# A change to a kernel

A Trainium2 kernel in raw Bass. Each change is traced through the code before it is run; then its result is given, and at the end why.

## The inputs

From the reference program:

~~~python
D_MODEL = 1024
BATCH = 1
SEQ = 1024
DEPTH = 2
GRID_W = 64
CTX_LEN = 256
ATT_HEADS = 8
ATT_KV_HEADS = 2
ATT_HEAD_DIM = 64
ATT_WIDTH = ATT_HEADS * ATT_HEAD_DIM
KV_WIDTH = ATT_KV_HEADS * ATT_HEAD_DIM
WINDOW = 128
BLOCK = 128
ROPE_BASE = 10000.0
M_HEADS = 4
M_HEAD_DIM = 128
M_WIDTH = M_HEADS * M_HEAD_DIM
CONV_K = 5
CHUNK = 128
N_DIR = 2
MIX_WIDTH = ATT_WIDTH + M_WIDTH
EPS = 1e-6
SPLIT_SIZES = (ATT_WIDTH, KV_WIDTH, KV_WIDTH, ATT_WIDTH, M_WIDTH, M_WIDTH, M_WIDTH, M_WIDTH, M_WIDTH, N_DIR * M_HEADS, N_DIR * M_HEADS)
IN_COLS = 2 * ATT_WIDTH + 2 * KV_WIDTH + 5 * M_WIDTH + 2 * N_DIR * M_HEADS
DEPTH_2 = 1
MIX_WIDTH_2 = D_MODEL
N_MIXERS = 4
GROUP_WIDTH = MIX_WIDTH_2 // N_MIXERS
ATT_HEADS_2 = 4
ATT_VDIM = GROUP_WIDTH // ATT_HEADS_2
ATT_QK = ATT_VDIM // 2
Q_BLOCK = 128
CONV_WIDTH = 31
CONV_GROUPS = 4
FNET_GROUPS = 4
SGU_CHUNK = 128
SGU_GROUPS = 4
D_FF = 4 * D_MODEL
A_COLS = 3 * GROUP_WIDTH
B_COLS = 2 * GROUP_WIDTH
C_COLS = GROUP_WIDTH
def setup_inputs(seed=0):
    out = dict(first_inputs(seed))
    for name, value in second_inputs(seed + 1).items():
        if name != "x":
            out[name + "_2"] = value
    return out
def setup_inputs(seed=0):
    import zlib
    import numpy as np
    out = dict(_drawn_inputs(seed))
    spreads = {}
    factors = {'norm_g': 4.315, 'conv_b': 24.695, 'sink': 8.0, 'head_g': 5.747}
    for name, (base, spread) in spreads.items():
        noise = np.random.default_rng([zlib.crc32(name.encode()), seed]).standard_normal(out[name].shape)
        drawn = base * np.exp(spread * noise) if base else spread * noise
        out[name] = __import__('jax').numpy.asarray(drawn.astype(out[name].dtype))
    for name, factor in factors.items():
        out[name] = (out[name] * factor).astype(out[name].dtype)
    return out
~~~

## The kernel

This version passes the check below. Parts that the changes do not touch are left out, as marked.

~~~python
from contextlib import ExitStack
import numpy as np
import concourse.bass as bass
from concourse import mybir
F32 = mybir.dt.float32
BF16 = mybir.dt.bfloat16
F16 = mybir.dt.float16
F32R = mybir.dt.float32r
ACT = mybir.ActivationFunctionType
ALU = mybir.AluOpType
AX_X = mybir.AxisListType.X
P = 128
D_MODEL = 1024
KT = D_MODEL // P
SEQ, CTX = 1024, 256
NX, NC = SEQ // P, CTX // P
NTOK = SEQ + CTX
NTILE = NX + NC
DEPTH = 2
HEADS, KV, DH = 8, 2, 64
# ... lines 21 to 25 left out
WIN = 3 * P
NKEY = WIN + CTX
# ... lines 28 to 40 left out
class Chain:
    def __init__(self, sem):
        self.sem, self.base, self.n = sem, 0, 0
    def start(self, base):
        self.base, self.n = base, 0
    def __call__(self, eng, ins):
        ins.then_inc(self.sem, 1)
        self.n += 1
        eng.wait_ge(self.sem, self.base + self.n)
def host_constants():
# ... lines 51 to 100 left out
    rows, four = np.arange(P)[:, None, None], np.arange(4)[None, :, None]
# ... lines 102 to 113 left out
def host_layout(inputs):
    f = np.float32
    def rows(w):
        return w.reshape(w.shape[0] // P, P, w.shape[1]).transpose(1, 0, 2)
# ... lines 118 to 120 left out
    def spread(v):
        return np.broadcast_to(v[None], (P,) + v.shape)
# ... lines 123 to 134 left out
    o["conv_w"] = cols(i["conv_w"]).transpose(0, 1, 3, 2)
    gate = np.zeros((36, DEPTH, 2), f)
    for d in range(2):
        for n in range(2):
# ... lines 139 to 157 stand in the diff
    blocks = (np.concatenate([hg[:, 0:P], ha[:, 0:P], hg[:, P:], ha[:, P:]], 1), np.concatenate([hc, hv], 1),
              np.concatenate([hu, hvv], 1), np.concatenate([hq, hk], 1))
    o["w_in2"] = np.stack([rows(b) for b in blocks])
    o["w_out2"] = np.stack([rows(b) for b in np.split(two["w_out"], 2, 1)])
    o["w_up"] = np.stack([rows(b) for b in np.split(two["w_up"], D_FF // FG, 1)])
    o["w_down"] = np.stack([rows(b) for b in np.split(two["w_down"], D_FF // FG, 0)])
    o["lam"] = spread(np.stack([two[n] for n in ("lam_q1", "lam_k1", "lam_q2", "lam_k2")]))
    o["subln_g"] = np.tile(two["subln_g"], 2)[:, None]
    o["norm1_g"], o["norm2_g"], o["final_g2"] = cols(two["norm1_g"]), cols(two["norm2_g"]), spread(i["final_g_2"])
# ... lines 167 to 179 left out
def build(nc, A, out):
    with ExitStack() as ctx:
        def sb(name, shape, dt=F32):
            return ctx.enter_context(nc.sbuf_tensor(f"{name}_sb", shape, dt))
        ident = sb("ident", [P, P])
# ... lines 185 to 188 left out
        ident_bf = sb("ident_bf", [P, P], BF16)
# ... lines 190 to 200 left out
        sink = sb("sink", [P, DEPTH, HEADS])
# ... lines 202 to 209 left out
        lsum = sb("lsum", [P, 2, HEADS])
# ... lines 211 to 213 left out
        recip = sb("recip", [P, 2, HEADS])
# ... lines 215 to 218 left out
        XH, XL, V_TM, TW, TS = 0, 10240, 20480, 22016, 38400
        QT, KR, CST, ROWS, TRIG, ROPE, ACC = 26112, 31232, 33920, 36504, 39064, 41112, 42904
# ... lines 221 to 226 left out
        def part(at, *shape):
            n = int(np.prod(shape))
            assert at + n <= ARENA, (at, shape)
            return shaped(arena[:, at:at + n], shape)
        def rounded(name, at, *shape):
            n = int(np.prod(shape))
            assert at + n <= ARENA, (at, shape)
            return shaped(nc.alloc_sbuf_tensor_at(f"{name}_sb", [P, n], F32R, offset=arena_at + 4 * at)[:, :], shape)
# ... lines 235 to 240 left out
        v_tm = part(V_TM, NTILE + 2, P)
# ... lines 242 to 257 left out
        q_t = part(QT, 4, NTILE, P)
# ... lines 259 to 265 left out
        acc = part(ACC, 1292)
        mqk_st = [part(ACC + 1292 + NTOK * u, NTOK) for u in range(2)]
        row_hl = [rounded(f"row_hl{n}", ROWS + NTOK * n, NTOK) for n in range(2)]
# ... lines 269 to 280 stand in the diff
        dec_y = [part(XL + 6152 + 512 * d, MH, P) for d in range(2)]
        p_t = [part(XL + 7176 + 512 * d, MH, P) for d in range(2)]
        q_w = [part(XL + 8200 + 512 * d, MH, P) for d in range(2)]
        k_w = [part(XL + 9224 + 512 * d, MH, P) for d in range(2)]
        qk_ring = [[part(TW + 2048 * d + 1024 * u, 2 * MH, P) for u in range(2)] for d in range(2)]
        mv_ring = [[part(CST + 384 + 1032 * d + 516 * u, MH, MD + 1) for u in range(2)] for d in range(2)]
        w_out = part(QT, KT, D_MODEL)
        mix_st = [part(XL + 5120 + 1024 * u, KT, P) for u in range(2)]
# ... lines 289 to 297 left out
        gate, gate_c, final_g = part(ACC, D_MODEL), part(ACC + 1024, D_MODEL), part(ACC + 1024, D_MODEL)
        sq_junk = part(ROWS, D_MODEL)
        sq_last = part(ROWS + 1024, D_MODEL)
        ps = ctx.enter_context(nc.psum_tensor("ps", [P, 8, 512], F32))
# ... lines 302 to 386 left out
        def first_block_layer(l, block, sems):
            def sem(name):
                sems.append(nc.alloc_semaphore(name=f"{name}_{l}"))
                return sems[-1]
            def sem_per_layer(name):
                return {l: sem(name)}
# ... lines 393 to 405 left out
            ada_own = ada_sems("own", 4) if l == 0 else None
            ada_after = ada_sems("after", 2) if l < DEPTH - 1 else None
# ... lines 408 to 415 left out
            pads = sem_per_layer("pads")
# ... lines 417 to 420 left out
            ft_trig, ft_mm, ft_ev, ft_rot, ft_rope_a, ft_rope, ft_conv, ft_silu = [sem_per_layer(n) for n in (
                "ft_trig", "ft_mm", "ft_ev", "ft_rot", "ft_rope_a", "ft_rope", "ft_conv", "ft_silu")]
            ft_rotfree = sem_per_layer("ft_rotfree")
            ft_az_st = sem_per_slot("ft_az_st")
            ft_chain = {l: Chain(sem("ft_chain"))}
            g_abs, g_ln, g_rows, g_exp, g_tr, g_cols = [sem_per_layer(n) for n in (
                "g_abs", "g_ln", "g_rows", "g_exp", "g_tr", "g_cols")]
            g_chain = {l: Chain(sem("g_chain"))}
            g_act_chain = {l: Chain(sem("g_act_chain"))}
            a_mask = sem_per_layer("a_mask")
# ... lines 431 to 438 stand in the diff
                "m_s", "m_k", "m_m", "m_w", "m_y", "m_d", "m_kw", "m_qs", "m_p", "m_num", "m_del", "m_c", "m_h", "m_init")]
            m_chain = {l: Chain(sem("m_chain"))}
            m_inv = sem_per_layer("m_inv")
            m_sel_ld, m_zero, m_high, m_rows = sem("m_sel_ld"), sem("m_zero"), sem("m_high"), sem("m_rows")
            p_w, p_fg = sem_per_layer("p_w"), sem_per_layer("p_fg")
            p_x, p_o, p_z, p_store = [sem_per_slot(n) for n in ("p_x", "p_o", "p_z", "p_store")]
            p_sig, p_sum, p_hg, p_sq, p_ms, p_rs, p_hn, p_hz, p_tr, p_ev, p_att, p_mm, p_gated, p_new = [sem_per_layer(n) for n in (
                "p_sig", "p_sum", "p_hg", "p_sq", "p_ms", "p_rs", "p_hn", "p_hz", "p_tr", "p_ev", "p_att", "p_mm", "p_gated", "p_new")]
            f_sq, f_ms, f_rs, f_x = [sem(n) for n in ("f_sq", "f_ms", "f_rs", "f_x")] if l == DEPTH - 1 else 4 * [None]
            def query_blocks(eng, body):
                nt = layer_tiles(l)
                for b in range(2):
                    body(b, b, WIN, WIN)
                with eng.Fori(1, NX // 2 - 1) as i:
                    for u in range(2):
                        body(2 * i + u, u, WIN, WIN)
                for b in range(NX - 2, nt):
                    body(b, b % 2, WIN if b < NX else 0, None if b == nt - 1 else WIN if b + 1 < NX else 0)
            def turned(n_win):
                return (2, 3) if n_win else (1, 1)
            def tm_products():
                made = []
                for b in range(4):
                    for t in range(NTILE if b >= 2 else layer_tiles(l)):
                        made.append((b, t))
# ... lines 464 to 475 left out
            def _(sp):
# ... lines 477 to 479 left out
                def load_main(of, s, bufs, k):
# ... lines 481 to 483 left out
                    sp.dma_start(bufs[k % n], A["w_ada"][of, k][:, 0:2 * D_MODEL]).then_inc(s["ld"][k % n], 16)
                def load_gate(of, s, bufs, k):
                    sp.wait_ge(s["use"], KT + max(0, k - 1))
                    sp.dma_start(bufs[k % 2], A["w_ada"][of, k][:, 2 * D_MODEL:]).then_inc(s["ld"][k % 2], 16)
# ... lines 488 to 503 left out
                def norm_tm(l):
# ... lines 505 to 518 left out
                    for i, (b, t) in enumerate(made):
# ... lines 520 to 524 left out
                        if t == 0 and b == 3:
                            sp.wait_ge(tm_mm, i)
                            for n in (1, 2):
                                sp.dma_start(ft_raw[n % 2], A["w_ft"][l, n - 1]).then_inc(ft_w[l][n % 2], 16)
# ... lines 529 to 532 left out
                def ft(l):
# ... lines 534 to 536 left out
                    for n in range(3, F_TILES):
                        sp.wait_ge(ft_mm[l], n - 1)
                        sp.dma_start(ft_raw[n % 2], A["w_ft"][l, n - 1]).then_inc(ft_w[l][n % 2], 16)
                def attention(l):
                    sp.wait_ge(ft_silu[l], 8)
                    sp.dma_start(wmask, A["wmask"].bitcast(BF16)).then_inc(a_mask[l], 16)
                    for u in range(2):
                        sp.wait_ge(ft_az_st[l][u], 16 * 2)
                    def load_az(b, u):
                        sp.dma_start(az_st[u], az_dram[l][:, :, b, :].rearrange("j p n -> p j n")).then_inc(a_az[l][u], 16)
# ... lines 547 to 550 left out
                    with sp.Fori(0, NX // 2 - 1) as i:
                        for u in range(2):
                            sp.wait_ge(a_out[l], 2 * i + u + 1)
                            load_az(2 * i + u + 2, u)
                    if l < DEPTH - 1:
                        for t in range(NX, NTILE):
                            sp.wait_ge(a_out[l], t - 1)
                            load_az(t, t % 2)
                def mlstm(l):
# ... lines 560 to 564 left out
                    def step(j, tiles, outputs, next_tile, next_outputs):
# ... lines 566 to 571 left out
                        if j == 1:
                            sp.wait_ge(a_out[l], nt)
                            sp.dma_start(w_out, A["w_out"][l]).then_inc(p_w[l], 16)
                    mlstm_steps(step, nt > NX)
                def output(l):
                    nt = layer_tiles(l)
                    if l == DEPTH - 1:
                        sp.dma_start(final_g, A["final_g"]).then_inc(p_fg[l], 16)
# ... lines 580 to 630 left out
            def _(pe):
# ... lines 632 to 708 left out
                def ft(l):
# ... lines 710 to 749 left out
                    for n, row in enumerate((row_a, row_w, row_b)):
                        for t in range(NTILE):
                            mm = pe.transpose(ps[:, n, 36 * t:36 * t + 36], row[:, t * P:(t + 1) * P], ident[0:36, 0:36])
# ... lines 753 to 755 left out
                    mm.then_inc(g_tr[l], 1)
                def attention(l):
                    pe.wait_ge(g_cols[l], 4)
# ... lines 759 to 778 stand in the diff
                        n = 0
                        for bank, tiles, copied, done in zip((4, 5), turned(n_win), (a_t_dve, a_t_act), (a_t, a_t2)):
                            if not isinstance(s, int) or s > 0:
                                pe.wait_ge(copied[l], s)
                            for at in range(tiles):
# ... lines 784 to 806 stand in the diff
                        for h in range(HEADS):
                            turn(s0 + h, h, n_win)
                            if h + 2 < HEADS:
                                scores(s0 + h + 2, b, u, h + 2, n_win)
# ... lines 811 to 830 stand in the diff
                    pe.wait_ge(m_init[l], 1)
                    pe.wait_ge(m_high, 3)
                    pe.wait_ge(m_rows, 2)
# ... lines 834 to 961 left out
            def _(dve):
                def bcast(col, n):
                    return col.unsqueeze(2).to_broadcast([col.shape[0], col.shape[1], n])
                def setup():
# ... lines 966 to 969 left out
                    dve.tensor_copy(ident_bf[:, :], ident[:, :]).then_inc(setup_dve, 1)
                    dve.tensor_scalar(neg_sink[:, :, :], sink[:, :, :], -1.0, None, ALU.mult).then_inc(setup_dve, 1)
                def rows_of(s, of, rows, bias, bank):
                    dve.memset(rows, 0.0).then_inc(s["row"], 1)
# ... lines 974 to 976 left out
                    for j in range(4):
                        at = slice(32 * j, 32 * j + 2)
                        dve.tensor_tensor(rows[at, :], ps[at, bank, :], bias[at, 0, :], ALU.add).then_inc(s["row"], 1)
                def columns_of(s, of, bank):
# ... lines 981 to 986 left out
                    dve.scalar_tensor_tensor(out=mod_scale[:, :, :], in0=mod[:, :, KT:2 * KT], scalar=1.0,
                                             in1=norm_g[:, of, :].unsqueeze(1).to_broadcast([P, 2, KT]), op0=ALU.add, op1=ALU.mult).then_inc(s["mod"], 1)
# ... lines 989 to 994 left out
                def scale_rows(t):
                    c = t % 8
                    dve.wait_ge(nt_sq, t + 1)
                    dve.tensor_scalar(stat[:, 1, c:c + 1], stat[:, 0, c:c + 1], 1.0 / D_MODEL, EPS, ALU.mult, ALU.add).then_inc(nt_ms, 1)
                    dve.wait_ge(nt_rs, t + 1)
                    dve.tensor_scalar(xt[t % 3], xt[t % 3], stat[:, 2, c:c + 1], None, ALU.mult).then_inc(nt_xs, 1)
                def low_tm(b):
                    dve.wait_ge(tm_w_hi, b + 1)
                    dve.tensor_tensor(tm_lo[b], tm_raw[b], tm_hi[b].bitcast(F32), ALU.subtract).then_inc(tm_w_lo, 1)
# ... lines 1004 to 1011 left out
                def norm_tm(l):
# ... lines 1013 to 1086 left out
                    dve.memset(v_tm[:, NX + 1, :], 0.0).then_inc(pads[l], 1)
# ... lines 1088 to 1103 left out
                def low_ft(n):
                    u = n % 2
                    dve.wait_ge(ft_w_hi, n)
                    dve.tensor_tensor(ft_lo[u], ft_raw[u], ft_hi[u].bitcast(F32), ALU.subtract).then_inc(ft_w_lo, 1)
# ... lines 1108 to 1212 left out
                def attention(l):
                    ch, fin = a_chain[l], a_fin[l]
                    def head_max(s, u, h, n_win):
                        dve.wait_ge(a_s[l], s + 1)
                        r = h % 2
                        at = ps_flat[:, 1024 * r + P:1024 * r + P + NKEY] if n_win else ps[:, 2 * r + 1, 0:CTX]
                        ch.start(s)
# ... lines 1220 to 1239 stand in the diff
                        later = not isinstance(b, int) or b > 0
# ... lines 1241 to 1248 stand in the diff
                                head_max(s0 + h + 2, 1 - u, h + 2 - HEADS, next_win)
                            if h == HEADS - 3:
# ... lines 1251 to 1261 stand in the diff
                        dve.wait_ge(m_high, n + 1)
                        dve.tensor_tensor(row_hl[n][64:100, :], (row_m, row_i)[n], row_hl[n][0:36, :].bitcast(F32), ALU.subtract).then_inc(m_rows, 1)
                    def rows(g):
                        return slice(g * DH, (g + 1) * DH)
                    def split_keys(g):
                        own, other, at = rows(g), rows(1 - g), slice(P + g * NTOK, P + (g + 1) * NTOK)
                        dve.tensor_copy(k_hi[other, at], k_raw[own, at])
                        dve.wait_ge(a_kh[l], g + 1)
                        dve.tensor_tensor(k_lo[other, at], k_raw[own, at], k_hi[own, at].bitcast(F32), ALU.subtract).then_inc(a_kl[l], 1)
# ... lines 1271 to 1299 stand in the diff
                    dve.memset(c_state, 0.0).then_inc(m_init[l], 1)
                    def before(n, d, tile):
                        c = n - 2 * (NTILE - nt)
# ... lines 1303 to 1323 left out
                    def denominators(n, d, tile):
# ... lines 1325 to 1332 left out
                        dve.reciprocal(den[:, d, 3, :], den[:, d, 2, :]).then_inc(m_inv[l], 1)
# ... lines 1334 to 1356 left out
                def output(l):
                    nt = layer_tiles(l)
                    def heads_norm(t, u):
# ... lines 1360 to 1367 left out
                        dve.tensor_tensor(h_n.rearrange("p (h v) -> p h v", h=MH), h_g[u].rearrange("p (h v) -> p h v", h=MH),
                                          bcast(stat[:, 2, 0:MH], MD), ALU.mult).then_inc(p_hn[l], 1)
                    def residual(t, u, gate):
# ... lines 1371 to 1379 left out
                        if l == DEPTH - 1:
                            dve.wait_ge(f_sq, t + 1)
                            dve.tensor_scalar(stat[:, 1, 4:5], stat[:, 0, 4:5], 1.0 / D_MODEL, EPS, ALU.mult, ALU.add).then_inc(f_ms, 1)
# ... lines 1383 to 1407 left out
            def _(act):
# ... lines 1409 to 1412 left out
                def high_tm(b):
                    act.wait_ge(tm_w[b], 16)
                    act.activation(tm_hi[b], tm_raw[b], ACT.Copy).then_inc(tm_w_hi, 1)
                def high_ft(n):
                    u = n % 2
                    act.wait_ge(ft_w[l][u], 16 * ((n + 1) // 2))
                    act.activation(ft_hi[u], ft_raw[u], ACT.Copy).then_inc(ft_w_hi, 1)
                def norm_tm(l):
# ... lines 1421 to 1425 left out
                    def keep(t):
                        act.wait_ge(nt_tr, t + 1)
                        act.activation(x_hat[:, 0:4, t, :], ps[:, 2 * (t % 2), :].rearrange("p (k n) -> p k n", k=4), ACT.Copy).then_inc(nt_ev_act, 1)
                    def high(p):
                        act.wait_ge(nt_mod, p + 1)
                        act.activation(xn_hi[:, :, 2 * p:2 * p + 2, :].rearrange("p k t n -> p k (t n)"), xm[p % 2], ACT.Copy).then_inc(nt_hi, 1)
# ... lines 1432 to 1488 left out
                def ft(l):
# ... lines 1490 to 1492 left out
                    act.activation(row_b, ps_flat[64:100, 0:NTOK], ACT.Copy).then_inc(ft_ev[l], 1)
                    def raw(r, n, u, ntok):
# ... lines 1495 to 1497 left out
                        act.activation(cst[u][:, 0:ntok], ps_flat[:, 1536 * u:1536 * u + ntok], ACT.Copy).then_inc(ft_ev[l], 1)
# ... lines 1499 to 1525 left out
                    def taps_in(c, u, ntok):
# ... lines 1527 to 1531 left out
                        act.activation(cst[u][:, 2:2 + SEQ], ps_flat[:, 1536 * u:1536 * u + SEQ], ACT.Copy).then_inc(ft_ev[l], 1)
# ... lines 1533 to 1550 left out
                def attention(l):
                    def exps(s, u, h, n_win):
                        act.wait_ge(a_nm[l], s + 1)
                        r, n = h % 2, n_win + CTX
                        at = ps_flat[:, 1024 * r + P:1024 * r + P + NKEY] if n_win else ps[:, 2 * r + 1, 0:CTX]
                        act.activation(prob[r][:, 0:n], at, ACT.Exp, bias=neg_max[:, u, h:h + 1], scale=DH ** -0.5,
                                       accum_out=lsum[:, u, h:h + 1]).then_inc(a_e[l], 1)
                    def query_block(b, u, n_win, next_win):
                        s0 = HEADS * b
# ... lines 1560 to 1566 stand in the diff
                            elif next_win is not None:
                                exps(s0 + h + 2, 1 - u, h + 2 - HEADS, next_win)
                            if h == HEADS - 2:
                                act.wait_ge(a_sink[l], b + 1)
                                act.activation(sink_e[:, u, :], sink_e[:, u, :], ACT.Exp).then_inc(a_sink_e[l], 1)
                    act.wait_ge(ft_silu[l], 8)
                    for g in range(KV):
                        own, at = slice(g * DH, (g + 1) * DH), slice(P + g * NTOK, P + (g + 1) * NTOK)
                        act.activation(k_hi[own, at], k_raw[own, at], ACT.Copy).then_inc(a_kh[l], 1)
                    exps(0, 0, 0, WIN)
                    exps(1, 0, 1, WIN)
                    query_blocks(act, query_block)
                def mlstm(l):
                    nt = layer_tiles(l)
                    def weigh_keys(n, d, tile):
                        act.wait_ge(m_k[l], n + 1)
                        if not isinstance(n, int) or n >= 2:
                            act.wait_ge(m_del[l], n - 1)
                        w_col = cols[:, 1].rearrange("p t r -> p (t r)")
                        for h in range(MH):
                            ins = act.activation(k_w[d][:, h, :], ps[:, 3, h * P:(h + 1) * P], ACT.Copy,
# ... lines 1588 to 1593 left out
                    def divide(n, d, tile):
                        act.wait_ge(m_inv[l], n - 2 * (NTILE - nt) + 1)
                        for h in range(MH):
                            num = ps[:, 4 + h // 2, (MD + 1) * (h % 2):(MD + 1) * (h % 2) + MD]
                            ins = act.activation(h_dir[d][:, tile, h * MD:(h + 1) * MD], num, ACT.Copy, scale=den[:, d, 3, h:h + 1])
                        ins.then_inc(m_h[l], 1)
# ... lines 1600 to 1663 left out
            def _(pool):
# ... lines 1665 to 1671 left out
                def ft(l):
# ... lines 1673 to 1680 left out
                    rope(0, N_K, 1)
                    rope(1, N_Q, 0)
                    rope(2, N_Q + 1, 1)
# ... lines 1684 to 1706 stand in the diff
                        pool.wait_ge(a_qh[l], 2 * b + 2)
                        if b == 6:
                            pool.wait_ge(m_sel_ld, 16)
                            pool.tensor_copy(sel_hl[0:100, :, :], sel_raw[0:100, :, :]).then_inc(m_high, 1)
                            pool.wait_ge(m_high, 3)
                        elif b % 2 == 0:
                            zeros = v_tm[32:64, 0:1, :].to_broadcast([32, NTILE, P])
# ... lines 1714 to 1718 left out
                def output(l):
# ... lines 1720 to 1726 left out
                    def attended(t, u):
                        pool.wait_ge(p_mm[l], t - 1)
                        pool.tensor_copy(mix_st[u][:, 0:4, :], att_t[:, :, t, :]).then_inc(p_att[l], 1)
                    def heads(t, u):
# ... lines 1731 to 1765 left out
        def second_block(number, block, sems):
            def sem(name):
                sems.append(nc.alloc_semaphore(name=f"{name}_{number}"))
# ... lines 1769 to 1825 left out
            def _(sp):
                def load_x(t, u):
                    if not isinstance(t, int) or t >= 2:
                        sp.wait_ge(x_ld[u], 8 * (t - u) if not isinstance(t, int) else 16 * (t // 2))
                    sp.dma_start(x_res[:, t, :], x_dram[DEPTH][t]).then_inc(x_ld[u], 16)
# ... lines 1831 to 1885 left out
            def _(pe):
# ... lines 1887 to 1933 left out
                def attention():
                    pe.wait_ge(qk_ev, 4)
                    for n in range(8):
# ... lines 1937 to 1941 left out
                        rows = slice(32 * (n % 4), 32 * (n % 4) + 32)
# ... lines 1943 to 1971 left out
                    def values(s, b, h):
                        pe.wait_ge(d_t_act, s + 1)
                        if h == 0 and (not isinstance(b, int) or b > 0):
                            pe.wait_ge(d_o, b)
                        for n in range(NX):
                            mm = pe.matmul(ps[:, 6, DH * h:DH * (h + 1)], w_t[h % 2][:, n, :], v2_tm[:, n, DH * h:DH * (h + 1)],
                                           start=n == 0, stop=n == NX - 1)
                        mm.then_inc(d_pv, 1)
                    def turn_out(b):
                        pe.wait_ge(d_on, b + 1)
                        for j in range(2):
                            mm = pe.transpose(ps[:, 7, j * P:(j + 1) * P], o_tm[:, j * P:(j + 1) * P], ident[:, :])
                        mm.then_inc(d_att, 1)
                    def query_block(b, u):
                        last, first = isinstance(b, int) and b == NX - 1, isinstance(b, int) and b == 0
# ... lines 1987 to 2101 left out
                def mlp():
# ... lines 2103 to 2119 left out
                    def down(g, u, hi=w_down_hi, lo=w_down_lo):
                        pe.wait_ge(dn_lo, g + 1)
                        pe.wait_ge(h_low, FT * g + FT)
                        for t in range(NX):
                            for c in range(2):
# ... lines 2125 to 2127 left out
                                at, cols, rows = ps[:, 4 + (2 * t + c) % 4, :], slice(512 * c, 512 * (c + 1)), slice(t * P, (t + 1) * P)
# ... lines 2129 to 2150 left out
            def _(dve):
                def bcast(col, n):
                    return col.unsqueeze(2).to_broadcast([col.shape[0], col.shape[1], n])
# ... lines 2154 to 2197 left out
                def attention():
                    ch, fin = d_chain, d_fin
# ... lines 2200 to 2233 left out
                    def query_block(b, u):
                        for h in range(4):
                            s = 4 * b + h
                            last = isinstance(b, int) and b == NX - 1
# ... lines 2238 to 2360 left out
            def _(act):
# ... lines 2362 to 2441 left out
                def attention():
# ... lines 2443 to 2458 left out
                    def query_block(b, u):
                        for h in range(4):
                            s = 4 * b + h
                            last = isinstance(b, int) and b == NX - 1
# ... lines 2463 to 2634 left out
~~~

## The check

Each version is built for the chip and then run in the instruction-level simulator with its race detector on. The run must end, and the outputs must be finite and agree with the reference within bounds. A version can fail by a data race, a semaphore race, a deadlock, NaN or inf, wrong values, a read of memory that it has not written, or a refusal by the build. The simulator fills memory that was never written with NaN and refuses most reads of bytes that still belong to an earlier tile. The race detector takes semaphore waits and drains, with what follows from them, as order. Queue order serves between TensorE's matmuls and transposes, except in the row-tile case below; on another engine it does not order a compute instruction's write after an earlier compute instruction's read, whatever the distance. It also counts as data races, when nothing orders them, two engines on one PSUM bank and 32-partition quadrant, reads included; two matmuls from different row tiles of one tiling mode into one bank and quadrant; and two Pool instructions in which different Q7 cores both read or both write the same 16 partitions, the cores being counted from each operand's start partition. A wait on an engine's compute instruction covers its earlier compute instructions. Most reads of SBUF or PSUM bytes last written under another tensor's name are refused, padding included.

## Change 1, to the kernel above

~~~diff
--- before.py
+++ after.py
@@ -139,19 +139,22 @@
             at = 2 * MH * n + MH * d
             gate[32 * d:32 * d + MH, :, n] = i["gate_b"][:, at:at + MH].T
     o["gate_b"] = gate
-    o["sink"], o["final_g"] = spread(i["sink"]), spread(i["final_g"])
+    o["sink"] = spread(i["sink"].reshape(DEPTH, KV, HEADS // KV).transpose(0, 2, 1).reshape(DEPTH, HEADS))
+    o["final_g"] = spread(i["final_g"])
     cut = np.cumsum((HEADS * DH, KV * DH, KV * DH, HEADS * DH, MW, MW, MW, MW, MW, 2 * MH, 2 * MH))
     w_tm, w_ft = [[] for _ in TM_WIDTH], []
     for w in i["w_in"]:
         aq, ak, av, az, mq, mk, mv, mo, mz, mi, mf, _ = np.split(w, cut, 1)
         for kept, m in zip(w_tm, (mz, mo, mv[:, 0:3 * MD], np.concatenate([mv[:, 3 * MD:], av, mi, mf], 1))):
             kept.append(rows(m))
-        q = [np.concatenate([aq[:, DH * j:DH * (j + 1)], aq[:, DH * (j + 4):DH * (j + 5)]], 1) for j in range(4)]
-        w_ft.append(np.stack([rows(m) for m in [ak] + q + sum([np.split(m, 4, 1) for m in (az, mq, mk)], [])]))
+        q, z = [[np.concatenate([m[:, DH * j:DH * (j + 1)], m[:, DH * (j + 4):DH * (j + 5)]], 1) for j in range(4)] for m in (aq, az)]
+        w_ft.append(np.stack([rows(m) for m in [ak] + q + z + sum([np.split(m, 4, 1) for m in (mq, mk)], [])]))
     for b, kept in enumerate(w_tm):
         o[f"w_tm{b}"] = np.stack(kept)
     o["w_ft"] = np.stack(w_ft)
-    o["w_out"] = np.stack([rows(w) for w in i["w_out"]])
+    heads = i["w_out"][:, 0:HEADS * DH].reshape(DEPTH, KV, HEADS // KV, DH, D_MODEL).transpose(0, 2, 1, 3, 4)
+    paired = np.concatenate([heads.reshape(DEPTH, HEADS * DH, D_MODEL), i["w_out"][:, HEADS * DH:]], 1)
+    o["w_out"] = np.stack([rows(w) for w in paired])
     two = {k[:-2]: v[0] for k, v in i.items() if k.endswith("_2") and k != "final_g_2"}
     w = two["w_in"]
     hq, hk, hv, ha, hg, hc, hu, hvv = np.split(w, 8, 1)
@@ -269,12 +272,11 @@
         sel_raw, sel_hl = part(ROWS + 4 * NTOK, 2 * MH, P), rounded("sel_hl", ROWS + 4 * NTOK, 2 * MH, P)
         att_t = part(XH, 4, NTILE, P)
         prob = [part(XH + 5120 + NKEY * u, NKEY) for u in range(2)]
-        prob_t = [part(XH + 6400 + NKEY * u, NKEY // P, P) for u in range(2)]
-        q_hl = [rounded(f"q_hl{g}", XH + 7680 + 512 * g, 4, P) for g in range(KV)]
+        prob_t = [[part(XL + 3776 + NKEY * (2 * u + g), NKEY // P, P) for g in range(KV)] for u in range(2)]
+        q_hl = [[rounded(f"q_hl{u}{g}", XH + 6400 + 1024 * u + 512 * g, 4, P) for g in range(KV)] for u in range(2)]
         az_st = [part(XH + 8704 + 512 * u, 4, P) for u in range(2)]
         k_hi = rounded("k1_hi", XL, P + KV * NTOK)
         k_lo = rounded("k1_lo", KR, P + KV * NTOK)
-        att_tm = part(XL + 2688, HEADS, DH)
         wmask = part(XL + 3200, 3 * WIN // 2).bitcast(BF16).rearrange("p (b k) -> p b k", b=3)
         h_dir = [part(XH + 5120, NTILE, MW), part(XL, NTILE, MW)]
         c_state = part(XL + 5120, 2 * MH, MD + 1)
@@ -431,8 +433,8 @@
             a_az = sem_per_slot("a_az")
             a_q, a_s, a_nm, a_e, a_t, a_t_act, a_t_dve, a_pv = [sem_per_layer(n) for n in (
                 "a_q", "a_s", "a_nm", "a_e", "a_t", "a_t_act", "a_t_dve", "a_pv")]
-            a_sink, a_sink_e, a_att, a_att_tr, a_out = [sem_per_layer(n) for n in (
-                "a_sink", "a_sink_e", "a_att", "a_att_tr", "a_out")]
+            a_sink, a_sink_e, a_inv, a_spread, a_gated, a_out = [sem_per_layer(n) for n in (
+                "a_sink", "a_sink_e", "a_inv", "a_spread", "a_gated", "a_out")]
             a_qh, a_kh, a_kl, a_k, a_t2 = [sem_per_layer(n) for n in ("a_qh", "a_kh", "a_kl", "a_k", "a_t2")]
             a_chain, a_fin = {l: Chain(sem("a_chain"))}, {l: Chain(sem("a_fin"))}
             m_s, m_k, m_m, m_w, m_y, m_d, m_kw, m_qs, m_p, m_num, m_del, m_c, m_h, m_init = [sem_per_layer(n) for n in (
@@ -759,20 +761,21 @@
                     pe.wait_ge(ft_rope[l], 5)
                     pe.wait_ge(a_mask[l], 16)
                     def scores(s, b, u, h, n_win):
-                        r, j, g = h % 2, h % 4, h // 4
+                        j, g = h // 2, h % 2
                         if j == 0:
                             pe.wait_ge(a_q[l], 2 * b + g + 1)
                             if isinstance(b, int) and b == 0:
                                 pe.wait_ge(a_k[l], g + 1)
+                        q = q_hl[u][g][:, j, :]
                         if n_win:
                             win, edge = bass.ds(b * P + g * NTOK, WIN), isinstance(b, int) and (b > 0) + (b == NX - 1)
-                            pe.matmul(ps[:, 2 * r, P:512], q_hl[g][:, j, :], k_hi[:, win], start=True, stop=False)
-                            pe.matmul(ps[:, 2 * r, P:512], q_hl[g][:, j, :], k_lo[:, win], start=False, stop=False)
-                            pe.matmul(ps[:, 2 * r, P:512], ident_bf[:, :], wmask[:, edge if isinstance(b, int) else 1, :],
+                            pe.matmul(ps[:, 2 * g, P:512], q, k_hi[:, win], start=True, stop=False)
+                            pe.matmul(ps[:, 2 * g, P:512], q, k_lo[:, win], start=False, stop=False)
+                            pe.matmul(ps[:, 2 * g, P:512], ident_bf[:, :], wmask[:, edge if isinstance(b, int) else 1, :],
                                       start=False, stop=True)
                         ctx = slice(P + g * NTOK + SEQ, P + (g + 1) * NTOK)
-                        pe.matmul(ps[:, 2 * r + 1, 0:CTX], q_hl[g][:, j, :], k_hi[:, ctx], start=True, stop=False)
-                        pe.matmul(ps[:, 2 * r + 1, 0:CTX], q_hl[g][:, j, :], k_lo[:, ctx], start=False, stop=True)\
+                        pe.matmul(ps[:, 2 * g + 1, 0:CTX], q, k_hi[:, ctx], start=True, stop=False)
+                        pe.matmul(ps[:, 2 * g + 1, 0:CTX], q, k_lo[:, ctx], start=False, stop=True)\
                             .then_inc(a_s[l], 1)
                     def turn(s, h, n_win):
                         pe.wait_ge(a_e[l], s + 1)
@@ -784,23 +787,25 @@
                                 mm = pe.transpose(ps[:, bank, at * P:(at + 1) * P], prob[h % 2][:, n * P:(n + 1) * P], ident[:, :])
                                 n += 1
                             mm.then_inc(done[l], 1)
-                    def values(s, b, h, n_win):
-                        pe.wait_ge(a_t_act[l], s + 1)
-                        pe.wait_ge(a_t_dve[l], s + 1)
-                        g, n_all = h // 4, (n_win + CTX) // P
+                    def values(b, j, n_win):
+                        pe.wait_ge(a_t_act[l], HEADS * b + 2 * j + 2)
+                        pe.wait_ge(a_t_dve[l], HEADS * b + 2 * j + 2)
+                        n_all = (n_win + CTX) // P
                         for n in range(n_all):
                             tile = b + n if n < n_win // P else NX + 2 + n - n_win // P
-                            mm = pe.matmul(ps[:, 6, DH * h:DH * (h + 1)], prob_t[h % 2][:, n, :],
-                                           v_tm[:, tile, g * DH:(g + 1) * DH], start=n == 0, stop=n == n_all - 1)
+                            for g in range(KV):
+                                mm = pe.matmul(ps[DH * g:DH * (g + 1), 6, P * j:P * (j + 1)], v_tm[:, tile, g * DH:(g + 1) * DH],
+                                               prob_t[j % 2][g][:, n, :], start=n == 0, stop=n == n_all - 1)
                         mm.then_inc(a_pv[l], 1)
-                    def turn_out(b):
-                        pe.wait_ge(a_att[l], b + 1)
+                    def spread_inverse(b, u):
+                        pe.wait_ge(a_inv[l], b + 1)
                         if not isinstance(b, int) or b > 0:
                             pe.wait_ge(a_out[l], b)
-                        att = att_tm.rearrange("p h d -> p (h d)")
                         for j in range(4):
-                            mm = pe.transpose(ps[:, 7, j * P:(j + 1) * P], att[:, j * P:(j + 1) * P], ident[:, :])
-                        mm.then_inc(a_att_tr[l], 1)
+                            for g in range(KV):
+                                column = recip[:, u, 2 * j + g:2 * j + g + 1].to_broadcast([P, DH])
+                                mm = pe.matmul(ps[DH * g:DH * (g + 1), 7, P * j:P * (j + 1)], column, ident[:, :], start=True, stop=True)
+                        mm.then_inc(a_spread[l], 1)
                     def query_block(b, u, n_win, next_win):
                         s0 = b * HEADS
                         later = not isinstance(b, int) or b > 0
@@ -811,20 +816,20 @@
                             elif next_win is not None:
                                 scores(s0 + h + 2, b + 1, 1 - u, h + 2 - HEADS, next_win)
                             if h == 1 and later:
-                                pe.wait_ge(a_att[l], b)
-                            if h > 0:
-                                values(s0 + h - 1, b, h - 1, n_win)
-                            elif later:
-                                values(s0 - 1, b - 1, HEADS - 1, 0 if isinstance(b, int) and b > NX else WIN)
+                                values(b - 1, 3, 0 if isinstance(b, int) and b > NX else WIN)
                             if h == 2 and later:
-                                turn_out(b - 1)
+                                spread_inverse(b - 1, 1 - u)
+                            if h == 3 and later:
+                                pe.wait_ge(a_gated[l], b)
+                            if h >= 3 and h % 2:
+                                values(b, h // 2 - 1, n_win)
                     scores(0, 0, 0, 0, WIN)
                     scores(1, 0, 0, 1, WIN)
                     pe.wait_ge(gt_ev, 1)
                     query_blocks(pe, query_block)
                     last = layer_tiles(l) - 1
-                    values(HEADS * last + HEADS - 1, last, HEADS - 1, WIN if last < NX else 0)
-                    turn_out(last)
+                    values(last, 3, WIN if last < NX else 0)
+                    spread_inverse(last, last % 2)
                 def mlstm(l):
                     nt = layer_tiles(l)
                     pe.wait_ge(a_out[l], nt)
@@ -1220,20 +1225,20 @@
                         ch(dve, dve.tensor_reduce(row_max[:, u, h:h + 1], at, AX_X, ALU.max, negate=True))
                         dve.tensor_scalar(neg_max[:, u, h:h + 1], row_max[:, u, h:h + 1], DH ** -0.5, neg_sink[:, l, h:h + 1],
                                           ALU.mult, ALU.min).then_inc(a_nm[l], 1)
-                    def divide(b, u):
-                        fin.start(2 * b)
+                    def invert(b, u):
+                        fin.start(b)
                         dve.wait_ge(a_sink_e[l], b + 1)
                         fin(dve, dve.tensor_tensor(lsum[:, u, :], lsum[:, u, :], sink_e[:, u, :], ALU.add))
-                        fin(dve, dve.reciprocal(recip[:, u, :], lsum[:, u, :]))
-                        dve.wait_ge(a_pv[l], HEADS * b + HEADS)
-                        if not isinstance(b, int) or b > 0:
-                            dve.wait_ge(a_att_tr[l], b)
-                        dve.tensor_tensor(att_tm, ps[:, 6, :].rearrange("p (h d) -> p h d", h=HEADS), bcast(recip[:, u, :], DH), ALU.mult)\
-                            .then_inc(a_att[l], 1)
+                        dve.reciprocal(recip[:, u, :], lsum[:, u, :]).then_inc(a_inv[l], 1)
                     def gate_out(b, u):
-                        dve.wait_ge(a_att_tr[l], b + 1)
+                        dve.wait_ge(a_pv[l], 4 * b + 4)
                         dve.wait_ge(a_az[l][u], (8 * (b - u) if not isinstance(b, int) else 16 * (b // 2)) + 16)
-                        dve.tensor_tensor(att_t[:, :, b, :], ps[:, 7, :].rearrange("p (j n) -> p j n", j=4), az_st[u], ALU.mult)\
+                        dve.tensor_tensor(att_t[:, :, b, :], ps[:, 6, :].rearrange("p (j n) -> p j n", j=4), az_st[u], ALU.mult)\
+                            .then_inc(a_gated[l], 1)
+                    def divide(b):
+                        dve.wait_ge(a_spread[l], b + 1)
+                        dve.wait_ge(a_gated[l], b + 1)
+                        dve.tensor_tensor(att_t[:, :, b, :], att_t[:, :, b, :], ps[:, 7, :].rearrange("p (j n) -> p j n", j=4), ALU.mult)\
                             .then_inc(a_out[l], 1)
                     def query_block(b, u, n_win, next_win):
                         s0 = HEADS * b
@@ -1241,8 +1246,10 @@
                         for h in range(HEADS):
                             dve.wait_ge(a_t[l], s0 + h + 1)
                             n = turned(n_win)[0]
-                            dve.tensor_copy(prob_t[h % 2][:, 0:n, :], ps[:, 4, 0:n * P].rearrange("p (n q) -> p n q", n=n))\
+                            dve.tensor_copy(prob_t[h // 2 % 2][h % 2][:, 0:n, :], ps[:, 4, 0:n * P].rearrange("p (n q) -> p n q", n=n))\
                                 .then_inc(a_t_dve[l], 1)
+                            if h == 2 and later:
+                                gate_out(b - 1, 1 - u)
                             if h + 2 < HEADS:
                                 head_max(s0 + h + 2, u, h + 2, n_win)
                             elif next_win is not None:
@@ -1251,11 +1258,9 @@
                                 dve.wait_ge(a_nm[l], s0 + HEADS)
                                 dve.tensor_tensor(sink_e[:, u, :], neg_max[:, u, :], sink[:, l, :], ALU.add).then_inc(a_sink[l], 1)
                             if h == 0 and later:
-                                divide(b - 1, 1 - u)
-                            if h == 3 and later:
-                                gate_out(b - 1, 1 - u)
-                            if h % 4 == 3 and next_win is not None:
-                                split_queries(b + 1, h // 4)
+                                invert(b - 1, 1 - u)
+                            if h == 4 and later:
+                                divide(b - 1)
                             if isinstance(b, int) and b == NX - 1 and h in (4, 5):
                                 low_rows(h - 4)
                     def low_rows(n):
@@ -1271,29 +1276,24 @@
                         if g == 0:
                             dve.wait_ge(a_kl[l], 1)
                             dve.tensor_tensor(k_lo[own, at], k_raw[own, at], k_hi[own, at].bitcast(F32), ALU.subtract).then_inc(a_k[l], 1)
-                    def split_queries(b, g):
-                        dve.wait_ge(a_qh[l], 2 * b + g + 1)
-                        dve.tensor_tensor(q_hl[g][rows(1 - g), :, :], q_t[rows(g), :, b, :], q_hl[g][rows(g), :, :].bitcast(F32), ALU.subtract)\
-                            .then_inc(a_q[l], 1)
                     dve.wait_ge(ft_silu[l], 8)
                     for k in (k_hi, k_lo):
                         dve.tensor_scalar(k[:, 0:P], ident[:, :], 0.0, None, ALU.mult)
-                    split_queries(0, 0)
                     split_keys(0)
                     spread_gates(l)
                     head_max(0, 0, 0, WIN)
                     head_max(1, 0, 1, WIN)
-                    split_queries(0, 1)
                     split_keys(1)
                     query_blocks(dve, query_block)
                     last = layer_tiles(l) - 1
-                    divide(last, last % 2)
+                    invert(last, last % 2)
                     gate_out(last, last % 2)
+                    divide(last)
                 def mlstm(l):
                     nt = layer_tiles(l)
                     ch = m_chain[l]
                     dve.wait_ge(a_out[l], nt)
-                    dve.wait_ge(a_pv[l], HEADS * nt)
+                    dve.wait_ge(a_spread[l], nt)
                     for d in range(2):
                         for u in range(2):
                             dve.memset(mv_ring[d][u][:, :, MD:MD + 1], 1.0)
@@ -1560,7 +1560,7 @@
                         for h in range(HEADS):
                             act.wait_ge(a_t2[l], s0 + h + 1)
                             m, n = turned(n_win)
-                            act.activation(prob_t[h % 2][:, m:m + n, :], ps[:, 5, 0:n * P].rearrange("p (n q) -> p n q", n=n), ACT.Copy)\
+                            act.activation(prob_t[h // 2 % 2][h % 2][:, m:m + n, :], ps[:, 5, 0:n * P].rearrange("p (n q) -> p n q", n=n), ACT.Copy)\
                                 .then_inc(a_t_act[l], 1)
                             if h + 2 < HEADS:
                                 exps(s0 + h + 2, u, h + 2, n_win)
@@ -1684,23 +1684,25 @@
                     rope(3, N_Q + 2, 0)
                     rope(4, N_Q + 3, 1)
                 def attention(l):
-                    def round_queries(b):
+                    def split_queries(b):
                         for g in range(KV):
-                            if not isinstance(b, int) or b > 0:
-                                pool.wait_ge(a_s[l], HEADS * (b - 1) + 4 * g + 4)
-                            own = slice(g * DH, (g + 1) * DH)
-                            pool.tensor_copy(q_hl[g][own, :, :], q_t[own, :, b, :]).then_inc(a_qh[l], 1)
+                            if b >= 2:
+                                pool.wait_ge(a_s[l], HEADS * (b - 2) + 7 + g)
+                            own, other, q = slice(g * DH, (g + 1) * DH), slice((1 - g) * DH, (2 - g) * DH), q_hl[b % 2][g]
+                            pool.tensor_copy(q[own, :, :], q_t[own, :, b, :]).then_inc(a_qh[l], 1)
+                            pool.wait_ge(a_qh[l], 2 * b + g + 1)
+                            pool.tensor_tensor(q[other, :, :], q_t[own, :, b, :], q[own, :, :].bitcast(F32), ALU.subtract).then_inc(a_q[l], 1)
                     pool.wait_ge(ft_rope[l], 5)
                     pool.wait_ge(ft_mm[l], F_TILES)
-                    round_queries(0)
+                    split_queries(0)
                     own, at = slice(DH, P), slice(P + NTOK, P + 2 * NTOK)
                     pool.wait_ge(a_kh[l], 2)
                     pool.wait_ge(a_kl[l], 2)
                     pool.tensor_tensor(k_lo[own, at], k_raw[own, at], k_hi[own, at].bitcast(F32), ALU.subtract).then_inc(a_k[l], 1)
-                    round_queries(1)
+                    split_queries(1)
                     pool.wait_ge(g_cols[l], 4)
                     for b in range(2, layer_tiles(l)):
-                        round_queries(b)
+                        split_queries(b)
                         n = b // 2 - 1
                         if b > 6:
                             continue
~~~

### Trace

1. The diff, hunk by hunk.
 - Host: `sink`, the `az` tiles and the attention rows of `w_out` are reordered into (j, g) pairs.
 - Arena: four `prob_t` tiles at XL+3776, four `q_hl` tiles at XH+6400, and `att_tm` removed.
 - Semaphores: `a_inv`, `a_spread`, `a_gated` replace `a_att`, `a_att_tr`.
 - PE: `scores` uses j=h//2, g=h%2. `values` writes bank 6 transposed, once per pair. `spread_inverse` writes bank 7.
 - DVE: `invert`, `gate_out`, `divide` replace the old pair, `split_queries` leaves, and the final wait becomes `a_spread`.
 - ACT: `prob_t` index.
 - Pool: `split_queries` does both the copy and the subtraction.

2. Does the layout agree? Index 2j+g holds original head 4g+j. `sink` is transposed to (j, g), and q tile j holds heads j and j+4, as does z. `w_out` rows run j, g, d, which is 128j+64g+d, and `att_t` has tile j with partition 64g+d. The values agree.

3. Space. `prob` ends at XH+6400. `q_hl` runs XH+6400 to XH+8448, below `az_st` at 8704. `k_hi` ends at XL+2688, `wmask` covers 3200 to 3776, and `prob_t` covers 3776 to 6336. `V_TM` starts 10240 above XL. Nothing live in attention overlaps. The `prob_t` bytes reach `h_dir[1]`, `c_state` and `dec_y[0]`. DVE `wait_ge(a_spread[l], nt)` stands before the `c_state` memset and covers every PE read of `prob_t`. PE waits for `a_out` at nt.

4. Are all `prob_t` bytes written before use? With a window DVE writes tiles 0,1 and ACT 2,3,4. Without it DVE writes 0 and ACT 1. `values` reads 5 or 2 tiles. Both counts meet. `q_hl` gets 64 rows from the copy and 64 from the subtraction, under its own name.

5. Is a `prob_t` slot overwritten early? Heads 0,1 use slot 0, heads 2,3 slot 1, and head 4 slot 0 again. PE issues `values(b,0)` at h=3, before `turn` of head 4, whose `a_t` and `a_t2` release the copies. `values(b,1)` precedes turn 6, `values(b,2)` precedes the next block's turn 0, and `values(b,3)` precedes its turn 2. A wait on a PE instruction covers the earlier ones, so each overwrite is ordered.

6. Banks 6 and 7. `values(b-1,3)` at h=1 brings `a_pv` to 4b, which `gate_out(b-1)` awaits. It gives `a_gated`=b, and PE waits for b before `values(b,0)`. Bank 7 is written after `a_out`>=b and read by `divide` after `a_spread`>=b+1. No two engines meet in either bank. In bank 6 the groups g=0 and g=1 are open together, but occupy partitions 0–63 and 64–127. The Trainium skill's PSUM page says first_mm clears per bank and quadrants written, so neither clears the other. Both use K=128, so no row tiles differ.

7. Is `spread_inverse` legal and right? The stationary operand is `recip` with step 0, [128,64] in SBUF fp32, the moving one is `ident`, and the output is 64x128 in PSUM. The result at (d,q) is recip[q]. That is the factor wanted. `divide` and `gate_out` each take one PSUM input.

8. Chains and reuse. `fin.start(b)` with one increment per block waits for b+1, and the count is b+1. `reciprocal` then gives `a_inv`. `recip[u]` is rewritten two blocks later, after `divide` has awaited `a_spread`. `lsum[u]` is next written by ACT after a later `a_nm`, which covers the reads. `divide(b)` waits `a_gated`>=b+1 before rereading `att_t`.

9. Deadlock? Middle block b=3: DVE h=0 needs `a_sink_e`>=3, given by ACT in block 2 at h=6. PE h=2 needs `a_inv`>=3 (DVE h=0) and `a_out`>=2 (DVE block 2, h=4). DVE h=2 needs `a_pv`>=12, given at PE h=1. PE h=3 needs `a_gated`>=3. DVE h=4 needs `a_spread`>=3, given at PE h=2. Block 0 skips these, and the tail calls `invert`, `gate_out`, `divide` against `values`, `spread_inverse`. The order advances. `az_st` is reloaded only after `a_out`.

10. Pool queries. For b=2 the wait is `a_s`>=7+g; even heads end with score count 7 and odd ones with 8, so the previous reads are finished. The copy increments `a_qh` to 2b+g+1 and Pool waits for that before `tensor_tensor`, so the subtraction reads finished bytes. PE awaits `a_q`>=2b+g+1, which only Pool now increments, in order.

11. What orders the last subtraction with the next Pool instruction? In each block the g=1 `tensor_tensor` reads `q_t[64:128]` and `q[64:128]` and writes rows 0–63, incrementing `a_q`. Next comes `pool.wait_ge(a_qh[l], 2 * b + 2)`. That value is reached by the g=1 copy, which stands before the subtraction. Formerly the copy was the last query instruction, so this wait covered it all; now it leaves the subtraction in flight.

12. Does that matter at b=6? `pool.wait_ge(m_sel_ld, 16)` is a DMA wait and says nothing about the subtraction. Then `pool.tensor_copy(sel_hl[0:100, :, :], sel_raw[0:100, :, :])` starts at partition 0, so partitions 64–79 are read by core 4, 80–95 by core 5 and 96–99 by core 6. The subtraction's inputs start at 64, so cores 0, 1 and 2 read those same groups. The check counts cores from each operand's start and calls two unordered Pool instructions a race when different cores both read the same 16 partitions. The Trainium skill's GPSIMD page likewise states that consecutive Pool instructions are no barrier between the Q7 cores. No Pool wait on `a_q` exists, and no wait on another engine's later work stands between.

13. Other neighbours. The copies and subtractions among themselves start at 0 or 64 with 64 rows, and each 16-partition group has one core. The `k_lo` piece starts at 64 too, so it fits. At b=2 and 4 the branch reads `v_tm[32:64]`; its destination lines are left out, so whether those writes clash with the subtraction's rows 0–63 is not decided here.

14. Weighing. Layout, PSUM order, slots and progress hold. The `sel_hl` copy at b=6 is unordered with the g=1 subtraction on every schedule, because the only guarding wait counts the wrong instruction. The expected result is a data race reported on Pool, at b=6 or earlier.

Verdict before the run: it fails with a data race (chance of passing: 9 in 100).

### Result

The version was refused by the build.

~~~text
AssertionError: a register-held lhsT / LDWEIGHTS address is not supported with float32 operands
  line 829, in attention: query_blocks(pe, query_block)
  line 456, in query_blocks: body(2 * i + u, u, WIN, WIN)
  line 819, in query_block: values(b - 1, 3, 0 if isinstance(b, int) and b > NX else WIN)
  line 797, in values: mm = pe.matmul(ps[DH * g:DH * (g + 1), 6, P * j:P * (j + 1)], v_tm[:, tile, g * DH:(g + 1) * DH],
~~~

## Trying a fix

The build refuses a float32 stationary operand at a register-held address. Change 1 turned the product in `values` round: `v_tm[:, tile, ...]` is now lhsT, with `tile = b + n`, and `query_blocks` takes `b` for blocks 2 to 5 from `eng.Fori`. Before, static `prob_t` was lhsT and `v_tm` the moving operand. One repair is to give `tile` a build-time value; swapping the operands back would undo the transposed output. The loop makes only two passes, so unrolling it in `query_blocks` suffices; the other printed stationary operands are static. The refusal also hid the fault of steps 11 and 12: Pool's `a_qh` wait leaves the g=1 subtraction in flight beside the `sel_hl` copy. That wait has to count `a_q`.

~~~diff
--- before.py
+++ after.py
@@ -452,5 +452,5 @@
                 for b in range(2):
                     body(b, b, WIN, WIN)
-                with eng.Fori(1, NX // 2 - 1) as i:
+                for i in range(1, NX // 2 - 1):
                     for u in range(2):
                         body(2 * i + u, u, WIN, WIN)
@@ -1707,5 +1707,5 @@
                         if b > 6:
                             continue
-                        pool.wait_ge(a_qh[l], 2 * b + 2)
+                        pool.wait_ge(a_q[l], 2 * b + 2)
                         if b == 6:
                             pool.wait_ge(m_sel_ld, 16)
~~~

With `range`, every `b` is an integer, so each `v_tm` address is static; the bodies already serve integers for blocks 0, 1, 6 and 7, and the mask edge stays 1 for 2 to 5. `a_q` reaches 2b+2 by Pool's own g=1 subtraction, so the new wait cannot deadlock and orders the later copies. Remaining risks are the step-0 stationary `recip` operand, never built so far, and Pool lines left out around `zeros`. A pass is more likely than not. Chance of passing: 77 in 100.

The patched version deadlocked.

~~~text
DeadlockException: Deadlock detected!
simulate(): machine quiescent with 45 timeline(s) still parked — deadlock:
  core 0 I-21183: parked on SemWait { wait: SyncWait { sync_type: semaphore, id: 199, ant_name: Some("a_out_0"), wait_mode: sem_ge_reg, wait_value: None, wait_reg: Some("SP_tmp_294") }, receive_overhead_ns: 0 }
  core 0 I-3017: parked on DeviceAcquire { device: Engine { engine: PE, component: WAIT_STAGE }, role: OTHER, parts: DeviceParts { mask: 65535, mode: 0 } }
  core 0 I-3017: parked on SemWait { wait: SyncWait { sync_type: semaphore, id: 203, ant_name: Some("a_k_0"), wait_mode: sem_ge_imm, wait_value: Some(2), wait_reg: None }, receive_overhead_ns: 29 }
  core 0 I-3018: parked on DeviceAcquire { device: Engine { engine: PE, component: WAIT_STAGE }, role: OTHER, parts: DeviceParts { mask: 65535, mode: 0 } }
[cut]
~~~

### A second try, on top of the first

The refusal is gone and the kernel builds; a deadlock of change 1, which the refusal hid and step 9 missed by tracing a middle block, now shows. The cut message has PE parked on `a_k_0` at 2. With `g = h % 2`, `scores` of head 1 already waits for `a_k` at 2; formerly head 4 was the first to do so. Pool gives the second count only after `a_kl` reaches 2, which DVE gives in `split_keys(1)`. DVE issues that after `head_max(1, 0, 1, WIN)`, which waits for `a_s` at 2, the count of PE's parked head 1. So PE, DVE and Pool wait in a ring. `split_keys(1)` has to stand before `head_max(1, ...)`; before both calls is simplest, since it needs only `a_kh` at 2 from ACT's opening copies.

~~~diff
--- before.py
+++ after.py
@@ -1282,7 +1282,7 @@
                     split_keys(0)
                     spread_gates(l)
+                    split_keys(1)
                     head_max(0, 0, 0, WIN)
                     head_max(1, 0, 1, WIN)
-                    split_keys(1)
                     query_blocks(dve, query_block)
                     last = layer_tiles(l) - 1
~~~

ACT makes both key copies before its first `exps`, so `split_keys(1)` finishes without PE, and Pool then brings `a_k` to 2. Pool's increment follows `a_kl` at 2, hence also DVE's first `a_k` increment, so PE's wait for 1 stays sound. The g=1 writes touch columns from P + NTOK on, which head 0 does not read. Risks left are counts in left-out lines and the values of the spread inverse, which no run has reached yet. Chance of passing: 77 in 100.

The patched version passed the check.

The pass confirms that the unrolled blocks build and that moving `split_keys(1)` ahead breaks the ring; no chip ran the patched version. The patch cures both faults, giving up the rolled loop on PE, DVE and ACT. The Pool wait was not tested alone, and at blocks other than 6, where part of Pool's code is left out, it may order more than needed. The first forecast's "never built so far" holds only for a finished build: block 1 traced `spread_inverse(0, 0)` before the refusal, so the `matmul` call had already taken the step-0 operand.

## Why change 1 failed

The deciding rule is the build's own: a float32 stationary operand needs an address fixed at build time. Before the change `v_tm` was the moving operand, which this rule does not name, so the same run-time loop built. The second rule is one of progress: a count that a product awaits must not depend on an engine already waiting for that product. Head order protected this before, since head 1 used the first key group.

On a chip. The build refuses this version, so no program exists and nothing reaches a chip.

The trace in hindsight. No step examined the stationary operand of `values`. Step 7 tested one only for `spread_inverse`, whose `recip[:, u, ...]` has a fixed address. Step 4 counted the tiles read and step 6 placed the banks, without asking what kind of value `b` is. Step 9 ran "Middle block b=3" with a plain number, though `isinstance(b, int)` and `Fori` show that blocks 2 to 5 were register expressions. Comparing the removed and added matmul lines would have shown a register-indexed tile moving into the lhsT place. Step 14 then expected a run-time race, though a build refusal comes before any run.

Step 9's "The order advances" and step 14's claim that progress holds do not stand: the deadlock lay before block 0, in the two `scores` calls and the two `head_max` calls that precede the blocks. With the new g = h % 2, tracing that opening for head 1 would have found it.

The Pool fault of steps 11 and 12 is a separate one. No run reached it alone, since the failing version was never run and the patched version already counts `a_q` in that wait.

To carry over. When a change swaps the two operands of a float32 matmul inside a run-time loop, check whether the new lhsT is indexed by the loop register, since the builder refuses that address. When it also reorders heads, trace the calls before the first block too.
